# A change to a kernel

A Trainium2 kernel in raw Bass. Each change is traced through the code before it is run; then its result is given, and at the end why.

## The inputs

From the reference program:

~~~python
D_MODEL = 1024
BATCH = 1
SEQ = 4096
DEPTH = 1
N_MEM = 256
D_MIX = D_MODEL
D_GLA = D_MIX // 2
GLA_HEADS = 4
GLA_DK = (D_GLA // 2) // GLA_HEADS
GLA_DV = D_GLA // GLA_HEADS
GLA_RANK = 16
GLA_NORMALIZER = 16.0
CHUNK = 64
D_POOL = D_MIX // 4
POOL_WINDOWS = (2, 4, 8, 16)
POOL_GROUP = D_POOL // len(POOL_WINDOWS)
D_MEM = D_MIX - D_GLA - D_POOL
MEM_HEADS = 4
MEM_DH = D_MEM // MEM_HEADS
EPS = 1e-6
SPLIT_SIZES = (
    GLA_HEADS * GLA_DK,
    GLA_HEADS * GLA_DK,
    D_GLA,
    GLA_RANK,
    D_GLA,
    D_POOL,
    D_POOL,
    D_MEM,
    D_MEM,
)
D_IN = int(sum(SPLIT_SIZES))
SPLIT_IDX = [int(i) for i in np.cumsum(SPLIT_SIZES)[:-1]]
kernel_name = "hybrid_gla_pool_memxattn_block"
_drawn_inputs = setup_inputs
def setup_inputs(seed: int = 0) -> dict:
    key = jax.random.key(seed)
    ks = jax.random.split(key, 14)
    f = jnp.float32
    return {
        "x": jax.random.normal(ks[0], (BATCH, SEQ, D_MODEL), f),
        "mem": jax.random.normal(ks[1], (BATCH, N_MEM, D_MODEL), f),
        "norm_g": 1.0 + 0.02 * jax.random.normal(ks[2], (D_MODEL,), f),
        "w_in": jax.random.normal(ks[3], (D_MODEL, D_IN), f) * D_MODEL ** -0.5,
        "w_gk_up": jax.random.normal(ks[4], (GLA_RANK, GLA_HEADS * GLA_DK), f) * GLA_RANK ** -0.5,
        "b_gk": 0.01 * jax.random.normal(ks[5], (GLA_HEADS * GLA_DK,), f),
        "gla_norm_g": 1.0 + 0.02 * jax.random.normal(ks[6], (GLA_DV,), f),
        "pool_w": jax.random.normal(ks[7], (len(POOL_WINDOWS), POOL_GROUP, POOL_GROUP), f) * POOL_GROUP ** -0.5,
        "pool_scale": 1.0 + 0.02 * jax.random.normal(ks[8], (D_POOL,), f),
        "mem_norm_g": 1.0 + 0.02 * jax.random.normal(ks[9], (D_MODEL,), f),
        "w_mem_kv": jax.random.normal(ks[10], (D_MODEL, 2 * D_MEM), f) * D_MODEL ** -0.5,
        "w_out": jax.random.normal(ks[11], (D_MIX, D_MODEL), f) * D_MIX ** -0.5,
        "final_g": 1.0 + 0.02 * jax.random.normal(ks[12], (D_MODEL,), f),
    }
def setup_inputs(seed=0):
    import zlib
    import numpy as np
    out = dict(_drawn_inputs(seed))
    spreads = {}
    factors = {'norm_g': 3.26,
     'b_gk': 52.401,
     'gla_norm_g': 194.51,
     'pool_scale': 110.64,
     'mem_norm_g': 63.144,
     'final_g': 24.219}
    for name, (base, spread) in spreads.items():
        noise = np.random.default_rng([zlib.crc32(name.encode()), seed]).standard_normal(out[name].shape)
        drawn = base * np.exp(spread * noise) if base else spread * noise
        out[name] = __import__('jax').numpy.asarray(drawn.astype(out[name].dtype))
    for name, factor in factors.items():
        out[name] = (out[name] * factor).astype(out[name].dtype)
    return out
~~~

## The kernel

This version passes the check below. Parts that the changes do not touch are left out, as marked.

~~~python
from contextlib import ExitStack
import numpy as np
import concourse.bass as bass
from concourse import mybir
ALU = mybir.AluOpType
ACT = mybir.ActivationFunctionType
AX = mybir.AxisListType
F32 = mybir.dt.float32
F16 = mybir.dt.float16
I32 = mybir.dt.int32
BF16 = mybir.dt.bfloat16
P = 128
D = 1024
KT = D // P
TB = 256
NT = TB // P
CHUNK = 64
# ... lines 18 to 20 left out
DV = 128
RANK = 16
NPAIR = HEADS // 2
NMEM = 256
MT = NMEM // P
HALO = 16
EPS = 1e-6
# ... lines 28 to 41 left out
O_X, O_XS, O_MIX, O_T, O_U, O_QB = 0, 8192, 24576, 32768, 41216, 43392
O_KD, O_KE, O_V, O_GATE, O_MHL = 47488, 49536, 51584, 55680, 63872
O_KAB, O_ST, O_S, O_Y, O_QM, O_SG, O_TP, O_END = 72064, 76160, 80256, 85376, 89472, 91520, 95616, 103808
QK, GV, UM, GG, PM = range(5)
# ... lines 46 to 49 left out
WO_SLOT = ((7, 0, 1, 2), (6, 3, 4, 5))
# ... lines 51 to 76 left out
def x_base(n):
    if isinstance(n, int) and n <= WHOLE:
        return 2 * n
    return XPARTS * n - 4 * WHOLE
# ... lines 81 to 86 left out
def hybrid_block(nc, xt, x, memt, w_qk, w_v, w_qm, w_g, w_p, w_ut, w_gk_up, vecs, pool_w, counts, w_mem, w_out,
                 final_g, out):
    NB = xt.shape[0]
    ctx = ExitStack()
    with ctx:
        def sb(name, shape, dt):
            return ctx.enter_context(nc.sbuf_tensor(name, shape, dt))
        def sem(name):
            return ctx.enter_context(nc.semaphore(name))
        wres = sb("wres", [P, 2 * NPROD, 2 * 4 * 256], F16)
        wv = sb("wv", [P, 2, KT, 512], F16)
        ring = sb("ring", [P, SLOTS, 2 * 4 * 256], F16)
        wlr = sb("wlr", [P, KT, 2 * RANK], F16)
# ... lines 100 to 105 left out
        fg = sb("fg", [P, D], F32)
# ... lines 107 to 111 left out
        eps = sb("eps", [P, 2], F32)
        sca = sb("sca", [P, 88], F32)
# ... lines 114 to 116 left out
        psum_p = sb("psum_p", [P, 8], F32)
        rsum = sb("rsum", [P, 8], F32)
        wmx = sb("wmx", [P, KT], F32)
        small = sb("small", [P, 16], F32)
# ... lines 121 to 126 stand in the diff
            ap = arena[:, off // 4:(off + size) // 4]
            if dt != F32:
                ap = ap.bitcast(dt)
            if len(shape) == 2:
                ap = ap.rearrange("p (a b) -> p a b", b=shape[1])
            if len(shape) == 3:
                ap = ap.rearrange("p (a b c) -> p a b c", b=shape[1], c=shape[2])
            if len(shape) == 4:
                ap = ap.rearrange("p (a b c d) -> p a b c d", b=shape[1], c=shape[2], d=shape[3])
            return ap
        gg_d = nc.dram_tensor("gate_parts", (P, NPROD + 1, 2048), F16).ap()
        pm_d = nc.dram_tensor("side_parts", (P, NPROD + 1, 2048), F16).ap()
        fold_d = nc.dram_tensor("fold_parts", (P, KT, 256), F32).ap()
        wo_d = nc.dram_tensor("out_parts", (P, 2, 4, 2, 2, 512), F16).ap()
        xb = view(O_X, [KT, TB], F32)
        xs = view(O_XS, [2, 2, 4, 512], F16)
        mixed = view(O_MIX, [KT, TB], F32)
        sq = view(O_MIX, [KT, TB], F32)
        ta = view(O_T, [2, TB], F32)
        tm = view(O_T + 2048, [2, TB], F32)
        tb = view(O_T + 4096, [2, TB], F32)
        te = view(O_T + 6144, [2, TB], F32)
        lrs = view(O_KE, [TB], F32)
# ... lines 150 to 155 stand in the diff
        qb = view(O_QB, [NPAIR, 2, TB], F32)
        kd = view(O_KD, [NPAIR, TB], F32)
        ke = view(O_KE, [NPAIR, TB], F32)
        osq = [view(o, [2, TB], F32) for o in (O_KD, O_KE)]
        v = view(O_V, [NT, 512], F32)
        gate = view(O_GATE, [KT, TB], F32)
        mhl = view(O_MHL, [2, KT, TB], F16)
        pt = view(O_XS + 8192, [NPAIR, 8, TB], F16)
        ket = view(O_KAB, [NT, HEADS, DK], F32)
        sT = view(O_ST, [NT, 2 * NPAIR, P], F32)
        S = view(O_S, [NC + 1, NPAIR, P], F32)
        yb = view(O_Y, [D], F32)
# ... lines 168 to 172 left out
        shadow = view(O_SG, [D], BF16)
        rqk = view(O_KAB, [KT, 512 + RANK], F32)
        rv = view(O_GATE, [KT, 512], F32)
        free16 = wres[:, 4:8, :].rearrange("p s c -> p (s c)")
        rum = free16.bitcast(F32).rearrange("p (k c) -> p k c", k=KT)
# ... lines 178 to 181 left out
        memb = rf[:, 0:2048].rearrange("p (k m) -> p k m", k=KT)
        wmraw = rf[:, 2048:6144].rearrange("p (k m) -> p k m", k=KT)
        wut = rf[:, 6144:8192].rearrange("p (k m) -> p k m", k=KT)
# ... lines 185 to 208 left out
        wo = [[ring[:, s, :].rearrange("p (r k c) -> p r k c", r=2, k=2) for s in half] for half in WO_SLOT]
# ... lines 210 to 240 left out
        bank = [ctx.enter_context(nc.psum_tensor(f"bank{i}", [P, 512], F32)) for i in range(8)]
# ... lines 242 to 249 left out
        def col(n):
            return sca[:, n:n + 1]
        sw, iw, sc_in = sca[:, 0:5], sca[:, 8:13], sca[:, 16:21]
        s_o, i_o, s_m, i_m, sc_q, sc_out, e_tmp, m_tmp = (col(n) for n in range(24, 32))
        s_vk, i_vk, e_vk, m_vk = (sca[:, n:n + 2] for n in (32, 34, 36, 38))
        s_v, s_k, i_v, i_k = (col(n) for n in (32, 33, 34, 35))
        sc_ms, sc_neg, s_g, i_g, e_g, m_g, sc_x, g_top = (col(n) for n in range(40, 48))
        gx = sca[:, 48:56]
        e_w, m_w, w_top, qm_s = sca[:, 56:61], sca[:, 64:69], sca[:, 72:82], sca[:, 82:83]
        all_w = [bank[b][:, g:g + 1] for g, b in ((QK, 7), (GV, 7), (UM, 5), (GG, 2), (PM, 5))]
        all_g, all_vk, all_o = bank[5][:, 7:8], bank[2][:, 8:10], bank[7][:, 16:24]
        scale = {QK: (sc_q, sc_in[:, QK:QK + 1]), UM: (sc_in[:, UM:UM + 1], qm_s),
                 GG: (sc_in[:, GG:GG + 1], sc_in[:, GG:GG + 1]), PM: (sc_in[:, PM:PM + 1], sc_in[:, PM:PM + 1])}
        c_out = {QK: (qtmp, kd), UM: (ub[:, :, HALO:], qtmp), GG: (gate[:, 0:2, :], gate[:, 2:4, :]),
                 PM: (gate[:, 4:6, :], gate[:, 6:8, :])}
        d_vec, d_late, d_up, d_mem, d_wut, d_x, d_res, d_store = (
            sem(n) for n in ("d_vec", "d_late", "d_up", "d_mem", "d_wut", "d_x", "d_res", "d_store"))
        d_slot = [sem(f"d_slot{s}") for s in range(SLOTS)]
        d_kept, d_fold, d_fg, d_new, d_new0, d_raw = (
            sem(n) for n in ("d_kept", "d_fold", "d_fg", "d_new", "d_new0", "d_raw"))
        d_tile = [sem(f"d_tile{n}") for n in range(STAGES + 1)]
        d_wot = [sem(f"d_wot{n}") for n in range(4)]
        d_wqk, d_wv, d_wqm, d_wg, d_wp = (sem(n) for n in ("d_wqk", "d_wv", "d_wqm", "d_wg", "d_wp"))
        built, ident_ok, zeroed, kept, mem_sq, mem_sum, mem_ms, mem_rs, mem_n = (
            sem(n) for n in ("built", "ident_ok", "zeroed", "kept", "mem_sq", "mem_sum", "mem_ms", "mem_rs",
                             "mem_n"))
        mem_kv, fold_done, fold_out = (sem(n) for n in ("mem_kv", "fold_done", "fold_out"))
        max_in, w_sq, w_tot, tops, o_sq2 = (sem(n) for n in ("max_in", "w_sq", "w_tot", "tops", "o_sq2"))
        g_ready, w_scaled, kv_scaled, o_scaled = (sem(n) for n in ("g_ready", "w_scaled", "kv_scaled", "o_scaled"))
        hi_vk, lo_vk, hi_o, lo_o, hi_wv, lo_wv, hi_lr, lo_lr = (
            sem(n) for n in ("hi_vk", "lo_vk", "hi_o", "lo_o", "hi_wv", "lo_wv", "hi_lr", "lo_lr"))
        hi_c, lo_c, cb_ok = (sem(n) for n in ("hi_c", "lo_c", "cb_ok"))
        pe_f = {QK: sem("pe_qk"), UM: sem("pe_um"), GG: sem("pe_gg"), PM: sem("pe_pm")}
        cp = {QK: sem("cp_qk"), UM: sem("cp_um"), GG: sem("cp_gg"), PM: sem("cp_pm")}
        ad = {QK: sem("ad_qk"), UM: sem("ad_um"), GG: sem("ad_gg"), PM: sem("ad_pm")}
        qm_hi, qm_lo = (sem(n) for n in ("qm_hi", "qm_lo"))
        pe_lr, pe_logit, pe_v, pe_out, pe_ket, pe_sc, pe_ms, pe_st, pe_rb = (
            sem(n) for n in ("pe_lr", "pe_logit", "pe_v", "pe_out", "pe_ket", "pe_sc", "pe_ms", "pe_st", "pe_rb"))
        pe_pt, pe_o, pe_msq, pe_pv = (sem(n) for n in ("pe_pt", "pe_o", "pe_msq", "pe_pv"))
        lr_out, sp_ok, ex_ok, v_out, gate_out, y_nm, x_sq = (
            sem(n) for n in ("lr_out", "sp_ok", "ex_ok", "v_out", "gate_out", "y_nm", "x_sq"))
        ket_out, p_exp, p_hi, rb_st, x_hi, o_sq, o_st, m_hi = (
            sem(n) for n in ("ket_out", "p_exp", "p_hi", "rb_st", "x_hi", "o_sq", "o_st", "m_hi"))
        z_ok, gk_ok, b_ok, bl_ok, q_ok, dec_ok, kd_ok, ke_ok, pooled, y_add, y_ok = (
            sem(n) for n in ("z_ok", "gk_ok", "b_ok", "bl_ok", "q_ok", "dec_ok", "kd_ok", "ke_ok", "pooled",
                             "y_add", "y_ok"))
        sT_ok, max_ok, nmax_ok, rs_ok, s_ok, pt_out, xn_ok, og_ok, mix_g, mix_m, mix_p, mmax_ok, m_lo = (
            sem(n) for n in ("sT_ok", "max_ok", "nmax_ok", "rs_ok", "s_ok", "pt_out", "xn_ok", "og_ok",
                             "mix_g", "mix_m", "mix_p", "mmax_ok", "m_lo"))
# ... lines 299 to 304 stand in the diff
            step(1, False, True, False)
            step(2, False, False, False)
            step(3, False, False, False)
            with eng.Fori(WHOLE, NB - 1) as i:
                step(i, False, False, False)
            step(NB - 1, False, False, True)
            tail(NB)
        def is_whole(i):
            return isinstance(i, int) and i < WHOLE
        def makes_gates(i):
            return isinstance(i, int) and i == WHOLE - 2
        def makes_queries(i):
            return isinstance(i, int) and i == WHOLE - 1
# ... lines 318 to 326 left out
        def _(sp):
# ... lines 328 to 384 left out
            def residual(j, t):
                if isinstance(j, int) and j == 0 and t == 0:
                    sp.wait_ge(lo_o, KT)
                else:
                    sp.wait_ge(d_store, (j * NT + t) * 16)
                sp.dma_start(yb, x[bass.ds(j * TB + t * P, P), :]).then_inc(d_res, 16)
            def store(j, t):
                sp.wait_ge(y_ok, j * NT + t + 1)
                sp.dma_start(out[bass.ds(j * TB + t * P, P), :], yb).then_inc(d_store, 16)
            def step(i, first, second, last):
                if not last:
                    sp.wait_ge(x_hi, x_base(i + 1))
# ... lines 397 to 402 stand in the diff
                    sp.wait_ge(lo_wv, 2)
                    sp.wait_ge(lo_c, LATER[QK] + 4)
                    sp.wait_ge(lo_lr, 1)
                    for n in range(STAGES):
# ... lines 407 to 414 left out
                    for n in range(2 * STAGES, KT):
# ... lines 416 to 419 left out
                if is_whole(i):
                    if second:
                        for k in range(KT):
# ... lines 423 to 443 left out
                else:
# ... lines 445 to 448 left out
                    residual(i - 1, 0)
# ... lines 450 to 457 left out
                store(i - 1, 0)
                residual(i - 1, 1)
                if second or makes_gates(i):
                    sp.wait_ge(pe_out, 4 * i - 1)
                    whole_in(GG, gg_d, (0, 1, 2))
                    whole_in(PM, pm_d, (3,))
                    sp.wait_ge(pe_out, 4 * i)
                    whole_in(GG, gg_d, (3,))
                    whole_in(PM, pm_d, (0, 1, 2))
                elif not last:
                    sp.wait_ge(pe_out, 4 * i - 1)
                    gates_in((0, 1, 2))
                    sides_in((0,))
                    sp.wait_ge(pe_out, 4 * i)
# ... lines 472 to 481 stand in the diff
            def rms_sum(n):
                pe.wait_ge(sq_add, 3 * (n + 1))
                nc.tensor.matmul(bank[3][:, 0:TB], ones[:, :], sq[:, 0, :], start=True, stop=True).then_inc(pe_rb, 1)
            def total(g):
                pe.wait_ge(w_sq, 2 * (g + 1))
                nc.tensor.matmul(all_w[g], ones[:, :], w_top[:, 2 * g:2 * g + 1], start=True, stop=False)
                nc.tensor.matmul(all_w[g], ones[:, :], w_top[:, 2 * g + 1:2 * g + 2], start=False,
# ... lines 489 to 492 left out
            def memory_kv():
                pe.wait_ge(d_mem, 32)
                pe.wait_ge(mem_n, KT)
                for j in range(2):
                    for k in range(KT):
                        mm = nc.tensor.matmul(bank[6][:, j * NMEM:(j + 1) * NMEM], wmraw[:, k, j * P:(j + 1) * P],
                                              memb[:, k, :], start=k == 0, stop=k == KT - 1)
                mm.then_inc(mem_kv, 1)
                pe.wait_ge(lr_out, 1)
                rms_sum(1)
                for j in range(MT):
                    for k in range(KT):
                        mm = nc.tensor.matmul(bank[7][:, j * 256:(j + 1) * 256], memb[:, k, j * P:(j + 1) * P],
                                              wmraw[:, k, 256:512], start=k == 0, stop=k == KT - 1)
                mm.then_inc(mem_kv, 1)
            def fold_pool():
                pe.wait_ge(d_wut, 16)
                pe.wait_ge(d_up, 32)
                for n in range(KT // 2):
                    if n >= 2:
                        pe.wait_ge(fold_out, n - 1)
                    for k in (2 * n, 2 * n + 1):
                        for g in range(2):
                            mm = nc.tensor.matmul(bank[4 + 2 * (n % 2)][:, (k % 2) * 256 + g * P:(k % 2) * 256 + g * P + P],
# ... lines 517 to 523 left out
            def split(ap, tiles, parts):
                last = (tiles - 1, 2)
                for k in range(tiles):
                    for n, (a, b) in enumerate(((0, 0), (0, 1), (1, 0))):
                        lhs, rhs = parts(k, a, b)
                        mm = nc.tensor.matmul(ap, lhs, rhs, start=k == 0 and n == 0, stop=(k, n) == last)
                return mm
            def whole(i, g, row, b):
                for j in range(2):
                    ap = bank[b][:, j * TB:(j + 1) * TB]
                    for k in range(KT):
# ... lines 535 to 540 left out
                        for n, (p, r) in enumerate(((0, 0), (0, 1), (1, 0))):
                            mm = nc.tensor.matmul(ap, whole_parts[g][c][:, p, k % 4, j * P:(j + 1) * P],
# ... lines 543 to 545 left out
            def product(i, g, c, b, name):
# ... lines 547 to 556 left out
                for j in range(2):
                    ap = region(g, name)[:, j * P:(j + 1) * P]
                    for k in range(4):
                        for n, (p, r) in enumerate(((0, 0), (0, 1), (1, 0))):
                            mm = nc.tensor.matmul(ap, w[:, p, k, j * P:(j + 1) * P], x_part(r, b)[:, k, :],
# ... lines 562 to 564 left out
            def phase(i, g, n):
# ... lines 566 to 570 left out
                for c, b, name in PHASES[n]:
                    mm = product(i, g, c, b, name)
# ... lines 573 to 576 left out
            def out_proj(j, n, arrived=None):
                t, h = n // 2, n % 2
                if n == 0:
                    pe.wait_ge(m_hi, j + 1)
                    pe.wait_ge(m_lo, j + 1)
                if n >= 2:
                    pe.wait_ge(y_add, 4 * j + n + 3)
                if arrived is not None and t == 0:
                    for s in WO_SLOT[h]:
                        pe.wait_ge(d_slot[s], 16 * loads("out", arrived, s))
                split(bank[h][:, :], KT, lambda k, p, r: (mhl[:, p, k, t * P:(t + 1) * P],
                                                          wo[h][k // 2][:, r, k % 2, :])).then_inc(pe_out, 1)
# ... lines 589 to 591 left out
            def bank_free(i, first, b):
                if first:
                    return
                pe.wait_ge(y_add, 4 * i - 1 + b)
            def step(i, first, second, last):
# ... lines 597 to 717 left out
                for t in range(NT):
                    for p in range(NPAIR):
                        n = t * NPAIR + p
                        for odd in range(2):
                            for h in range(2):
                                r = slice(64 * h, 64 * h + 64)
                                c = slice((2 * t + odd) * CHUNK, (2 * t + odd + 1) * CHUNK)
                                mm = nc.tensor.matmul(bank[6 + h][64 * odd:64 * odd + 64, n * CHUNK:(n + 1) * CHUNK],
# ... lines 726 to 728 left out
                def mem_scores(n):
# ... lines 730 to 736 left out
                    for h in range(2):
                        for r in range(2):
                            mm = nc.tensor.matmul(bank[b][:, h * NMEM:(h + 1) * NMEM], qst[:, p, h, t * P:(t + 1) * P],
                                                  kst[:, p, h, r, :], start=r == 0, stop=r == 1)
                    mm.then_inc(pe_ms, 1)
                def states(t):
                    for p in range(NPAIR):
                        for odd in range(2):
                            for e in range(2):
                                rows, h = slice(64 * odd, 64 * odd + 64), 2 * p + e
                                n = t * NPAIR + p
                                mm = nc.tensor.matmul(bank[5 - odd][64 * e:64 * e + 64, n * DV:(n + 1) * DV],
# ... lines 749 to 751 left out
                def turn_p(n, b):
                    pe.wait_ge(p_hi, 4 * i + n + 1)
                    pe.wait_ge(p_lo, 4 * i + n + 1)
                    for h in range(2):
                        for m in range(MT):
                            for r in range(2):
                                j = (h * MT + m) * 2 + r
                                mm = nc.tensor.transpose(b16[b][:, j * P:(j + 1) * P],
                                                         phl[n % 2][:, r, h, m * P:(m + 1) * P], ident16[:, :])
                    mm.then_inc(pe_pt, 1)
                def head_out(p, b):
# ... lines 763 to 769 left out
                    for c in range(NC):
                        mm = nc.tensor.matmul(o3[:, :, c * CHUNK:(c + 1) * CHUNK], S[:, c, p, :],
# ... lines 772 to 818 left out
                for p in range(NPAIR):
                    for m in range(MT):
                        for n, (a, b) in enumerate(((0, 0), (0, 1), (1, 0))):
                            for h in range(2):
                                c = (2 * p + h) * 64
                                mm = nc.tensor.matmul(bank[2][64 * h:64 * h + 64, p * TB:(p + 1) * TB],
                                                      vm[:, a, m, c:c + 64], pt[:, p, (h * MT + m) * 2 + b, :],
                                                      start=m == 0 and n == 0, stop=m == MT - 1 and n == 2)
                mm.then_inc(pe_pv, 1)
                if last:
                    head_ms(0)
                    head_ms(1)
                    quarter(3)
                else:
                    quarter(3)
                    head_ms(0)
# ... lines 835 to 844 stand in the diff
        @block.scalar
        def _(act):
            act.dma_start(vec[:, 0:26], vecs).then_inc(d_vec, 16)
            act.dma_start(pwb, pool_w).then_inc(d_up, 16)
# ... lines 849 to 851 left out
            def mem_squares():
                act.wait_ge(d_mem, 32)
                act.wait_ge(xn_ok, 2)
                nc.scalar.activation(msq, memb, ACT.Square).then_inc(mem_sq, 1)
            def mem_rstd():
                act.wait_ge(mem_ms, 1)
                nc.scalar.activation(rmem, bank[2][:, 0:NMEM], ACT.Ln, bias=eps[:, 0:1],
                                     scale=1.0 / D).then_inc(mem_rs, 1)
                act.wait_ge(mem_rs, 1)
                nc.scalar.activation(rmem, rmem, ACT.Exp, scale=-0.5).then_inc(mem_rs, 1)
            def sum_squares(g, count):
# ... lines 863 to 866 left out
                for h in range(2):
                    if h:
                        act.wait_ge(w_sq, 2 * g + 1)
                    nc.scalar.activation(shade[g], ap[h], ACT.Square,
                                         accum_out=w_top[:, 2 * g + h:2 * g + h + 1]).then_inc(w_sq, 1)
            def squares(n):
                act.wait_ge(d_x, 16 * (n + 1))
                nc.scalar.activation(sq, xb, ACT.Square).then_inc(x_sq, 1)
# ... lines 875 to 895 left out
            def weights_hi(g, chunks):
                act.wait_ge(w_scaled, g + 1)
                for c in chunks:
                    nc.scalar.activation(whole_parts[g][c][:, 0, :, :], block_of(g, c // 2, c % 2), ACT.Copy,
                                         scale=sw[:, g:g + 1]).then_inc(hi_c, 1)
# ... lines 901 to 918 left out
            def values_hi():
                act.wait_ge(kv_scaled, 1)
                nc.scalar.activation(vm[:, 0, :, :], vraw, ACT.Copy, scale=s_v).then_inc(hi_vk, 1)
                for h in range(2):
                    r = slice(64 * h, 64 * h + 64)
                    for half in range(2):
                        nc.scalar.activation(kst[64 * half:64 * half + 64, :, h, 0, :], kraw[r, :, :], ACT.Copy,
                                             scale=s_k[r, :]).then_inc(hi_vk, 1)
# ... lines 927 to 932 left out
            def tile_square(k):
# ... lines 934 to 936 left out
                nc.scalar.activation(shadow, stage[k % STAGES], ACT.Square, scale=o_gain[:, k:k + 1],
                                     accum_out=wmx[:, k:k + 1]).then_inc(o_sq2, 1)
            def out_hi(k):
# ... lines 940 to 945 left out
                nc.scalar.activation(wot[k % 4][:, :, 0, :], stage[n].rearrange("p (h c) -> p h c", h=2),
                                     ACT.Copy, scale=o_gain[:, k:k + 1]).then_inc(hi_o, 1)
            def early_copies(i, g):
                act.wait_ge(pe_f[g], 3 * i + 1)
                nc.scalar.activation(tp[LANE[g]][0], region3(g, "a"), ACT.Copy, scale=scale[g][0]).then_inc(cp[g], 1)
                nc.scalar.activation(tp[LANE[g]][1], region3(g, "b"), ACT.Copy, scale=scale[g][1]).then_inc(cp[g], 1)
            def second_copy(i, g):
                act.wait_ge(pe_f[g], 3 * i + 2)
                nc.scalar.activation(tp[LANE[g]][2], region3(g, "a"), ACT.Copy, scale=scale[g][0]).then_inc(cp[g], 1)
            def third_copy(i, g):
                act.wait_ge(pe_f[g], 3 * i + 3)
                nc.scalar.activation(tp[LANE[g]][0], region3(g, "a"), ACT.Copy, scale=scale[g][1]).then_inc(cp[g], 1)
# ... lines 958 to 960 left out
            x_plain(0)
            act.wait_ge(w_scaled, QK + 1)
            nc.scalar.activation(wlr[:, :, 0:RANK], rqk[:, :, 512:], ACT.Copy, scale=sw[:, QK:QK + 1]).then_inc(hi_lr, 1)
            weights_hi(QK, range(4))
# ... lines 965 to 972 stand in the diff
            def norm_y(j, t):
                act.wait_ge(y_add, 4 * (j + 1) + 2 * t + 2)
                act.wait_ge(pe_ms, 4 * (j + 1))
                nc.scalar.activation(junk, yb, ACT.Square, accum_out=ysum[:, 0:1]).then_inc(y_nm, 1)
                act.wait_ge(y_nm, 6 * j + 3 * t + 1)
                nc.scalar.activation(yr[:, 1:2], ysum[:, 0:1], ACT.Ln, bias=eps[:, 0:1],
                                     scale=1.0 / D).then_inc(y_nm, 1)
                act.wait_ge(y_nm, 6 * j + 3 * t + 2)
                nc.scalar.activation(yr[:, 0:1], yr[:, 1:2], ACT.Exp, scale=-0.5).then_inc(y_nm, 1)
            def step(i, first, second, last):
# ... lines 983 to 985 left out
                nc.scalar.activation(lrs[:, :], bank[3][:, 0:TB], ACT.Copy,
                                     scale=sc_in[:, QK:QK + 1]).then_inc(lr_out, 1)
                if not first and not second:
                    norm_y(i - 2, 1)
# ... lines 990 to 993 left out
                elif is_whole(i):
# ... lines 995 to 1040 left out
                def v_copy(t):
# ... lines 1042 to 1046 left out
                    nc.scalar.activation(v[:, t, :], bank[t][:, :], ACT.Copy,
                                         scale=sc_in[:, GV:GV + 1]).then_inc(v_out, 1)
# ... lines 1049 to 1151 left out
                def p_exp_of(n):
                    act.wait_ge(max_ok, 4 * i + n + 1)
                    nc.scalar.activation(nm[:, 2 * n:2 * n + 2], mx[:, 2 * n:2 * n + 2], ACT.Copy,
                                         scale=sc_neg).then_inc(nmax_ok, 1)
# ... lines 1156 to 1162 left out
                    for h in range(2):
                        a = nc.scalar.activation(pr[n % 2][:, h, :], bank[2 + n % 2][:, h * 256:(h + 1) * 256], ACT.Exp,
                                                 bias=nm[:, 2 * n + h:2 * n + h + 1], scale=sc_ms,
                                                 accum_out=psum_p[:, 2 * n + h:2 * n + h + 1])
                    a.then_inc(p_exp, 1)
                def p_hi_of(n):
# ... lines 1169 to 1171 left out
                    for h in range(2):
                        a = nc.scalar.activation(phl[n % 2][:, 0, h, :], pr[n % 2][:, h, :], ACT.Copy,
                                                 scale=rsum[:, 2 * n + h:2 * n + h + 1])
                    a.then_inc(p_hi, 1)
                def raw_gate(n):
                    if first:
# ... lines 1178 to 1181 left out
                        nc.scalar.activation(whole_out[g][n % 2], row_of(0, g, n % 2), ACT.Copy,
                                             scale=scale[g][n % 2]).then_inc(cp[g] if n % 2 == 0 else ad[g], 4)
# ... lines 1184 to 1203 left out
                if not first:
                    norm_y(i - 1, 0)
# ... lines 1206 to 1211 left out
                for p, b in ((0, 5), (1, 4)):
                    act.wait_ge(pe_o, 2 * i + p + 1)
                    nc.scalar.activation(osq[p], bank[b][:, :].rearrange("p (a t) -> p a t", a=2),
                                         ACT.Square).then_inc(o_sq, 1)
                if first:
                    tile_square(5)
                if not last and not is_whole(i + 1):
                    x_mixed(i + 1, SG3)
                    x_mixed(i + 1, SG1)
                for p in range(NPAIR):
                    act.wait_ge(pe_msq, 2 * i + p + 1)
                    nc.scalar.activation(osq[p], bank[6 + p][:, :].rearrange("p (a t) -> p a t", a=2), ACT.Ln,
                                         bias=eps[:, 0:1], scale=1.0 / DV).then_inc(o_st, 1)
                    act.wait_ge(o_st, 4 * i + 2 * p + 1)
                    nc.scalar.activation(osq[p], osq[p], ACT.Exp, scale=-0.5).then_inc(o_st, 1)
                if first:
                    act.wait_ge(cp[PM], 4)
                    silu(1, PM)
                    nc.scalar.preload_act_table_set(EXP_LN)
# ... lines 1231 to 1242 stand in the diff
            nc.vector.memset(keep[:, :], 1.0).then_inc(kept, 1)
            dve.wait_ge(kept, 1)
            nc.vector.memset(keep[:, 0:TB:CHUNK], 0.0).then_inc(kept, 1)
            steps = [0]
# ... lines 1247 to 1250 left out
            def exponents(src, s, inv, m_tmp=m_tmp, e_tmp=e_tmp):
                after(nc.vector.tensor_scalar(m_tmp, src, TINY, None, ALU.max))
                after(nc.vector.tensor_scalar(e_tmp.bitcast(I32), m_tmp.bitcast(I32), EXP_MASK, None, ALU.bitwise_and))
                nc.vector.tensor_scalar(s.bitcast(I32), e_tmp.bitcast(I32), -1.0, SCALE_FIELD, ALU.mult, ALU.add)
                after(nc.vector.tensor_scalar(inv.bitcast(I32), e_tmp.bitcast(I32), INV_FIELD, None, ALU.add))
            def root_exponents(src, s, inv, m_tmp=m_tmp, e_tmp=e_tmp):
# ... lines 1257 to 1259 left out
                nc.vector.tensor_scalar(s.bitcast(I32), e_tmp.bitcast(I32), -1.0, ROOT_SCALE, ALU.mult, ALU.add)
                after(nc.vector.tensor_scalar(inv.bitcast(I32), e_tmp.bitcast(I32), ROOT_INV, None, ALU.add))
            def weights_scale(g):
                c = slice(g, g + 1)
                dve.wait_ge(w_tot, TOTAL[g])
                root_exponents(all_w[g], sw[:, c], iw[:, c], m_w[:, c], e_w[:, c])
                nc.vector.tensor_scalar(sc_in[:, c], iw[:, c], sc_x, None, ALU.mult).then_inc(w_scaled, 1)
            def weights_lo(g, chunks):
                for c in chunks:
                    dve.wait_ge(hi_c, LATER[g] + c + 1)
                    w = whole_parts[g][c]
                    nc.vector.scalar_tensor_tensor(w[:, 1, :, :], block_of(g, c // 2, c % 2), sw[:, g:g + 1],
                                                   w[:, 0, :, :], ALU.mult, ALU.subtract).then_inc(lo_c, 1)
# ... lines 1273 to 1302 left out
            def add_2(i, g):
# ... lines 1304 to 1306 left out
                nc.vector.scalar_tensor_tensor(cut(c_out[g][1], 0), region3(g, "d"), scale[g][1], tp[LANE[g]][0],
                                               ALU.mult, ALU.add).then_inc(ad[g], 1)
            def fold_rows(n0, signal):
                for n, half in enumerate((4, 2, 1)):
                    if n:
                        dve.wait_ge(signal, n0 + n)
                    nc.vector.tensor_tensor(sq[:, 0:half, :], sq[:, 0:half, :], sq[:, half:2 * half, :],
                                            ALU.add).then_inc(signal, 1)
            def normalise(n):
                dve.wait_ge(rb_st, 2 * n + 2)
                for k in range(KT):
                    a = nc.vector.scalar_tensor_tensor(xb[:, k, :], xb[:, k, :], gx[:, k:k + 1], sq[:, 1, :],
                                                       ALU.mult, ALU.mult)
                    if k % (KT // 2) == KT // 2 - 1:
                        a.then_inc(xn_ok, 1)
            dve.wait_ge(d_vec, 16)
            nc.vector.tensor_reduce(g_top, g_in, AX.X, ALU.max, apply_absolute_value=True).then_inc(tops, 1)
# ... lines 1324 to 1331 left out
            weights_scale(QK)
            dve.wait_ge(hi_lr, 1)
            nc.vector.scalar_tensor_tensor(wlr[:, :, RANK:], rqk[:, :, 512:], sw[:, QK:QK + 1], wlr[:, :, 0:RANK],
                                           ALU.mult, ALU.subtract).then_inc(lo_lr, 1)
            nc.vector.tensor_scalar(sc_q, sc_in[:, QK:QK + 1], QSCALE, None, ALU.mult).then_inc(g_ready, 1)
            nc.vector.memset(qm_s, 2.0 ** -QBITS).then_inc(g_ready, 1)
            weights_lo(QK, range(4))
            def mixed_scale(n):
                dve.wait_ge(m_all, n + 1)
                nc.vector.tensor_scalar(m_tmp, bank[6][:, 0:1], TINY, None, ALU.max).then_inc(m_st, 1)
                dve.wait_ge(m_st, 4 * n + 1)
                nc.vector.tensor_scalar(e_tmp.bitcast(I32), m_tmp.bitcast(I32), EXP_MASK, None,
                                        ALU.bitwise_and).then_inc(m_st, 1)
                dve.wait_ge(m_st, 4 * n + 2)
                nc.vector.tensor_scalar(i_m.bitcast(I32), e_tmp.bitcast(I32), INV_FIELD, None,
                                        ALU.add).then_inc(m_st, 1)
                nc.vector.tensor_scalar(s_m.bitcast(I32), e_tmp.bitcast(I32), -1.0, SCALE_FIELD, ALU.mult,
                                        ALU.add).then_inc(m_st, 1)
# ... lines 1350 to 1357 stand in the diff
            def add_rows(j, n):
                t, h = n // 2, n % 2
                if h == 0:
                    dve.wait_ge(d_res, 16 * (NT * j + t + 1))
                dve.wait_ge(sc_ok, j + 1)
                dve.wait_ge(pe_out, 4 * j + n + 1)
                c = slice(h * 512, (h + 1) * 512)
                nc.vector.scalar_tensor_tensor(yb[:, c], bank[h][:, :], sc_out, yb[:, c], ALU.mult,
                                               ALU.add).then_inc(y_add, 1)
            def norm_rows(j, t):
                if isinstance(j, int) and j == 0 and t == 0:
                    dve.wait_ge(d_fg, 16)
                dve.wait_ge(y_add, 4 * (j + 1) + 2 * t + 2)
                dve.wait_ge(y_nm, 6 * j + 3 * t + 3)
                nc.vector.scalar_tensor_tensor(yb, yb, yr[:, 0:1], fg[:, :], ALU.mult, ALU.mult).then_inc(y_ok, 1)
            for n in range(4):
                nc.vector.memset(nm[:, n:n + 1], 0.0).then_inc(y_add, 1)
            def step(i, first, second, last):
# ... lines 1376 to 1379 left out
                for j in range(2):
                    nc.vector.tensor_scalar(tm[:, j, :], bank[5][:, j * TB:(j + 1) * TB], b_gk[:, j:j + 1], None,
                                            ALU.add).then_inc(z_ok, 1)
# ... lines 1383 to 1607 left out
                def rows(n):
                    if not first:
                        add_rows(i - 1, n)
# ... lines 1611 to 1624 left out
                rows(0)
# ... lines 1626 to 1636 left out
                rows(1)
                state(2)
                pt_copy(1, 7)
                state(3)
                pt_copy(2, 6)
                if not first:
                    norm_rows(i - 1, 0)
# ... lines 1644 to 1650 stand in the diff
                dve.wait_ge(gate_out, 2 * (i + 1))
                dve.wait_ge(pooled, 4 * (i + 1))
                nc.vector.tensor_tensor(mixed[:, 4:6, :], ub[:, :, HALO:], gate[:, 4:6, :], ALU.mult).then_inc(mix_p, 1)
# ... lines 1654 to 1660 stand in the diff
                    head(1, 4)
# ... lines 1662 to 1680 stand in the diff
            nc.gpsimd.memset(ones[:, :], 1.0).then_inc(built, 1)
            nc.gpsimd.memset(eps[:, 0:1], EPS)
            nc.gpsimd.memset(eps[:, 1:2], 0.0)
            nc.gpsimd.memset(ident[:, :], 0.0).then_inc(ident_ok, 1)
            nc.gpsimd.memset(causal[:, :], 1.0).then_inc(ident_ok, 1)
# ... lines 1686 to 1693 left out
            def fold_rows(n0):
                for n, half in enumerate((4, 2, 1)):
                    if n:
                        pool.wait_ge(sq_add, n0 + n)
                    nc.gpsimd.tensor_tensor(sq[:, 0:half, :], sq[:, 0:half, :], sq[:, half:2 * half, :],
                                            ALU.add).then_inc(sq_add, 1)
            def x_plain(n):
                for k in range(2):
                    pool.wait_ge(x_hi, x_base(n) + k + 1)
                    ap = [xs[:, 0, r, 2 * k:2 * k + 2, :].rearrange("p b (k t) -> p k b t", k=4) for r in range(2)]
                    nc.gpsimd.tensor_tensor(ap[1], xb[:, 4 * k:4 * k + 4, :].rearrange("p k (b t) -> p k b t", b=2),
                                            ap[0], ALU.subtract).then_inc(x_lo, 1)
            def x_mixed(n, b):
                m = X_READY[b]
                pool.wait_ge(x_hi, x_base(n) + m)
                nc.gpsimd.tensor_tensor(x_part(1, b), sg[(m - 3) % 2], x_part(0, b), ALU.subtract).then_inc(x_lo, 1)
# ... lines 1710 to 1843 left out
~~~

## The check

Each version is built for the chip and then run in the instruction-level simulator with its race detector on. The run must end, and the outputs must be finite and agree with the reference within bounds. A version can fail by a data race, a semaphore race, a deadlock, NaN or inf, wrong values, a read of memory that it has not written, or a refusal by the build. The simulator fills memory that was never written with NaN and refuses most reads of bytes that still belong to an earlier tile.

## Change 1, to the kernel above

~~~diff
--- before.py
+++ after.py
@@ -121,6 +121,7 @@
         ysum, yr, mmax = small[:, 0:2], small[:, 2:4], small[:, 4:8]
         kvmax = small[:, 8:12]
         idle = small[:, 12:15]
+        last_sum, last_bias, last_root = small[:, 8:10], small[:, 10:11], small[:, 11:12]
         g_in, g_mem, b_gk, o_gain = vec[:, 0:8], vec[:, 8:16], vec[:, 16:18], vec[:, 18:26]
         def view(off, shape, dt):
             size = int(np.prod(shape)) * (2 if dt in (F16, BF16) else 4)
@@ -150,6 +151,7 @@
         s2 = view(O_T, [2, HALO + TB], F32)
         s4 = view(O_T + 2176, [2, HALO + TB], F32)
         junk = view(O_QM, [D], BF16)
+        yt = [view(O_X + 4096 * t, [D], F32) for t in range(NT)]
         pr = [view(O_T + 2048 * b, [2, NMEM], F32) for b in range(2)]
         phl = [view(O_T + 4096 + 2048 * b, [2, 2, NMEM], F16) for b in range(2)]
         ub = view(O_U, [2, HALO + TB], F32)
@@ -299,6 +301,8 @@
         w_sum, halo_ok, sq_add, p_lo, x_lo, m_all, s_carry, sg_ok = (
             sem(n) for n in ("w_sum", "halo_ok", "sq_add", "p_lo", "x_lo", "m_all", "s_carry", "sg_ok"))
         m_st, sc_ok, cut_ok = (sem(n) for n in ("m_st", "sc_ok", "cut_ok"))
+        d_tail = [sem(f"d_tail{t}") for t in range(NT)]
+        half_max, y_gain, y_end = (sem(n) for n in ("half_max", "y_gain", "y_end"))
         block = ctx.enter_context(nc.Block())
         def run_blocks(eng, step, tail):
             step(0, True, False, False)
@@ -397,6 +401,10 @@
                     sp.wait_ge(x_lo, x_base(i + 1))
                     sp.dma_start(xb, xt[i + 1] if isinstance(i, int) else xt[bass.ds(i + 1, 1)].rearrange(
                         "a p k t -> (a p) k t")).then_inc(d_x, 16)
+                else:
+                    sp.wait_ge(x_lo, x_base(NB))
+                    for t in range(NT):
+                        sp.dma_start(yt[t], x[(NB - 1) * TB + t * P:(NB - 1) * TB + (t + 1) * P, :]).then_inc(d_tail[t], 16)
                 if first:
                     sp.wait_ge(fold_out, 4)
                     sp.dma_start(fold_d, rum[:, :, 0:256]).then_inc(d_fold, 16)
@@ -472,10 +480,12 @@
                     gates_in((3, 4, 5, 6))
                 store(i - 1, 1)
             def tail(n):
-                for t in range(NT):
-                    residual(n - 1, t)
-                    store(n - 1, t)
-                sp.wait_ge(d_store, 16 * NT * n)
+                r = (n - 1) * TB
+                sp.wait_ge(y_end, 1)
+                sp.dma_start(out[r:r + P, :], yt[0]).then_inc(d_store, 16)
+                sp.wait_ge(y_end, 2)
+                sp.dma_start(out[r + P:r + TB, 512:], yt[1][:, 512:]).then_inc(d_store, 16)
+                sp.wait_ge(d_store, 16 * (NT * n + 1))
             run_blocks(sp, step, tail)
         @block.tensor
         def _(pe):
@@ -835,10 +845,17 @@
                     head_ms(1)
             def tail(n):
                 mix_sum(n - 1)
-                for b in range(4):
-                    if b < 2:
-                        bank_free(n, False, b)
-                    out_proj(n - 1, b)
+                for q, b in enumerate((4, 5, 2, 3)):
+                    t, h = q // 2, q % 2
+                    for k in range(KT):
+                        if q == 0 and k % 2 == 0:
+                            pe.wait_ge(m_hi, n + k // 2)
+                            pe.wait_ge(m_lo, n + k // 2)
+                        for j, (p, r) in enumerate(((0, 0), (0, 1), (1, 0))):
+                            mm = nc.tensor.matmul(bank[b][:, :], mhl[:, p, k, t * P:(t + 1) * P],
+                                                  wo[h][k // 2][:, r, k % 2, :], start=k == 0 and j == 0,
+                                                  stop=k == KT - 1 and j == 2)
+                    mm.then_inc(pe_out, 1)
             for i in range(NB):
                 step(i, i == 0, i == 1, i == NB - 1)
             tail(NB)
@@ -965,8 +982,6 @@
             sum_squares(GV, 16)
             def mixed_hi(n):
                 act.wait_ge(m_st, 4 * n + 4)
-                if isinstance(n, int) and n == NB - 1:
-                    act.wait_ge(pe_out, 4 * n)
                 if isinstance(n, int) and n == 0:
                     act.wait_ge(lo_o, KT)
                 nc.scalar.activation(mhl[:, 0, :, :], mixed, ACT.Copy, scale=s_m).then_inc(m_hi, 1)
@@ -1231,12 +1246,37 @@
                 if not last and not is_whole(i + 1):
                     x_mixed(i + 1, SG2)
                     x_mixed(i + 1, SG4)
-                if last:
-                    norm_y(i - 1, 1)
             def tail(n):
-                mixed_hi(n - 1)
-                norm_y(n - 1, 0)
-                norm_y(n - 1, 1)
+                act.wait_ge(m_st, 4 * n)
+                act.wait_ge(pe_out, 4 * (n - 1))
+                for k in range(0, KT, 2):
+                    nc.scalar.activation(mhl[:, 0, k:k + 2, :], mixed[:, k:k + 2, :], ACT.Copy, scale=s_m).then_inc(m_hi, 1)
+                norm_y(n - 2, 1)
+                added, norms = 4 * n, 6 * (n - 1)
+                act.wait_ge(y_add, added + 2)
+                nc.scalar.activation(junk, yt[0], ACT.Square, accum_out=ysum[:, 0:1]).then_inc(y_nm, 1)
+                act.wait_ge(y_nm, norms + 1)
+                nc.scalar.activation(yr[:, 1:2], ysum[:, 0:1], ACT.Ln, bias=eps[:, 0:1], scale=1.0 / D).then_inc(y_nm, 1)
+                act.wait_ge(y_nm, norms + 2)
+                nc.scalar.activation(yr[:, 0:1], yr[:, 1:2], ACT.Exp, scale=-0.5).then_inc(y_nm, 1)
+                act.wait_ge(y_add, added + 3)
+                act.wait_ge(y_nm, norms + 3)
+                nc.scalar.activation(junk[:, 0:512], yt[1][:, 0:512], ACT.Square,
+                                     accum_out=last_sum[:, 0:1]).then_inc(y_nm, 1)
+                act.wait_ge(y_add, added + 4)
+                nc.scalar.activation(junk[:, 512:], yt[1][:, 512:], ACT.Square,
+                                     accum_out=last_sum[:, 1:2]).then_inc(y_nm, 1)
+                act.wait_ge(y_nm, norms + 5)
+                act.wait_ge(y_gain, 1)
+                nc.scalar.activation(last_root, last_sum[:, 1:2], ACT.Ln, bias=last_bias, scale=1.0 / D).then_inc(y_nm, 1)
+                act.wait_ge(y_nm, norms + 6)
+                nc.scalar.activation(last_root, last_root, ACT.Exp, scale=-0.5).then_inc(y_nm, 1)
+                act.wait_ge(y_nm, norms + 7)
+                act.wait_ge(y_gain, 2)
+                nc.scalar.activation(yt[1][:, 0:512], yt[1][:, 0:512], ACT.Copy, scale=last_root).then_inc(y_nm, 1)
+                act.wait_ge(y_nm, norms + 8)
+                r = (n - 1) * TB + P
+                act.dma_start(out[r:r + P, 0:512], yt[1][:, 0:512]).then_inc(d_store, 16)
             run_blocks(act, step, tail)
         @block.vector
         def _(dve):
@@ -1350,8 +1390,6 @@
                 dve.wait_ge(m_st, 4 * n + 3)
                 nc.vector.tensor_scalar(sc_out, i_m, i_o, None, ALU.mult).then_inc(sc_ok, 1)
             def mixed_lo(n):
-                if isinstance(n, int) and n == NB - 1:
-                    norm_rows(n - 1, 1)
                 dve.wait_ge(m_hi, n + 1)
                 nc.vector.scalar_tensor_tensor(mhl[:, 1, :, :], mixed, s_m, mhl[:, 0, :, :], ALU.mult,
                                                ALU.subtract).then_inc(m_lo, 1)
@@ -1644,7 +1682,8 @@
                 pt_copy(3, 7)
                 if not last:
                     dve.wait_ge(xn_ok, 2 * (i + 2))
-                rows(2)
+                if not last:
+                    rows(2)
                 if first:
                     head(0, 5)
                     head(1, 4)
@@ -1654,7 +1693,12 @@
                 dve.wait_ge(pe_pv, i + 1)
                 nc.vector.scalar_tensor_tensor(mixed[:, 6:8, :], bank[2][:, :].rearrange("p (a t) -> p a t", a=2), i_v,
                                                gate[:, 6:8, :], ALU.mult, ALU.mult).then_inc(mix_m, 1)
-                if not last:
+                if last:
+                    dve.wait_ge(mix_p, i + 1)
+                    dve.wait_ge(mix_m, i + 1)
+                    nc.vector.tensor_reduce(mmax[:, 2:3], mixed[:, 4:8, :], AX.XY, ALU.max,
+                                            apply_absolute_value=True).then_inc(half_max, 1)
+                else:
                     rows(3)
                 if not first:
                     head(0, 5)
@@ -1662,19 +1706,47 @@
                 dve.wait_ge(mix_p, i + 1)
                 dve.wait_ge(mix_m, i + 1)
                 dve.wait_ge(mix_g, 2 * (i + 1))
-                nc.vector.tensor_reduce(mmax[:, 1:2], mixed, AX.XY, ALU.max,
-                                        apply_absolute_value=True).then_inc(mmax_ok, 1)
                 if last:
-                    rows(3)
-                elif not first:
-                    norm_rows(i - 1, 1)
+                    nc.vector.tensor_reduce(mmax[:, 3:4], mixed[:, 0:4, :], AX.XY, ALU.max,
+                                            apply_absolute_value=True).then_inc(half_max, 1)
+                    dve.wait_ge(half_max, 2)
+                    nc.vector.tensor_tensor(mmax[:, 1:2], mmax[:, 2:3], mmax[:, 3:4], ALU.max).then_inc(mmax_ok, 1)
+                    rows(2)
+                else:
+                    nc.vector.tensor_reduce(mmax[:, 1:2], mixed, AX.XY, ALU.max,
+                                            apply_absolute_value=True).then_inc(mmax_ok, 1)
+                    if not first:
+                        norm_rows(i - 1, 1)
             def tail(n):
                 mixed_scale(n - 1)
-                mixed_lo(n - 1)
-                for t in range(NT):
-                    add_rows(n - 1, 2 * t)
-                    add_rows(n - 1, 2 * t + 1)
-                    norm_rows(n - 1, t)
+                for k in range(0, KT, 2):
+                    dve.wait_ge(m_hi, n + k // 2)
+                    nc.vector.scalar_tensor_tensor(mhl[:, 1, k:k + 2, :], mixed[:, k:k + 2, :], s_m, mhl[:, 0, k:k + 2, :],
+                                                   ALU.mult, ALU.subtract).then_inc(m_lo, 1)
+                add_rows(n - 2, 3)
+                norm_rows(n - 2, 1)
+                dve.wait_ge(sc_ok, n)
+                added, norms = 4 * n, 6 * (n - 1)
+                for q, b in enumerate((4, 5, 2, 3)):
+                    t, c = q // 2, slice(512 * (q % 2), 512 * (q % 2) + 512)
+                    if q % 2 == 0:
+                        dve.wait_ge(d_tail[t], 16)
+                    dve.wait_ge(pe_out, 4 * (n - 1) + q + 1)
+                    nc.vector.scalar_tensor_tensor(yt[t][:, c], bank[b][:, :], sc_out, yt[t][:, c], ALU.mult,
+                                                   ALU.add).then_inc(y_add, 1)
+                    if q == 1:
+                        dve.wait_ge(y_add, added + 2)
+                        dve.wait_ge(y_nm, norms + 3)
+                        nc.vector.scalar_tensor_tensor(yt[0], yt[0], yr[:, 0:1], fg[:, :], ALU.mult,
+                                                       ALU.mult).then_inc(y_end, 1)
+                    if q == 2:
+                        dve.wait_ge(y_nm, norms + 4)
+                        nc.vector.tensor_scalar(last_bias, last_sum[:, 0:1], 1.0 / D, EPS, ALU.mult, ALU.add).then_inc(y_gain, 1)
+                        nc.vector.tensor_tensor(yt[1][:, 0:512], yt[1][:, 0:512], fg[:, 0:512], ALU.mult).then_inc(y_gain, 1)
+                dve.wait_ge(y_add, added + 4)
+                dve.wait_ge(y_nm, norms + 7)
+                nc.vector.scalar_tensor_tensor(yt[1][:, 512:], yt[1][:, 512:], last_root, fg[:, 512:], ALU.mult,
+                                               ALU.mult).then_inc(y_end, 1)
             run_blocks(dve, step, tail)
         @block.gpsimd
         def _(pool):
~~~

### Trace

1. The hunks in order.
- `last_sum`, `last_bias`, `last_root` alias `small[:, 8:12]`, which is `kvmax`.
- `yt[t]` covers O_X + 4096t.
- New semaphores are `d_tail`, `half_max`, `y_gain`, `y_end`.
- SP loads the last residual rows into `yt` early, and its tail stores from `yt`.
- The PE tail uses banks 4, 5, 2, 3, by K pairs.
- ACT splits `mixed_hi`, moves `norm_y(NB-2, 1)` into its tail and adds the half-row norm and a DMA.
- DVE drops `norm_rows` from `mixed_lo`, delays `rows(2)`, splits the maximum and moves quarter 3 of block NB-2 into the tail.

2. `yt` space: O_X spans 0 to 8192, and `yt[0]` is 0..4096 and `yt[1]` 4096..8192, exactly `xb`. Could the load overwrite a live `xb`? SP waits `x_lo >= x_base(NB)`. Pool increments `x_lo` for a mixed part only after `x_hi >= x_base(n) + m`, so the final low part follows the final high part. An ordinary trip waits at the same place for `x_base(i + 1)`, so this wait has the same form. The printed lines name no other view over O_X. Closed on the printed lines.

3. `small[:, 8:12]`: every new scalar is written before it is read. Square writes `last_sum`, DVE writes `last_bias`, and ACT Ln writes `last_root` before Exp. The `kvmax` uses belong to the setup. No uninitialised read follows.

4. PE counts, with n = NB. Earlier blocks leave `m_hi` and `m_lo` at NB-1. The four tail pieces raise each to NB..NB+3. PE waits `n + k // 2`, so k=0 needs NB, k=2 needs NB+1 and k=6 needs NB+3. These match. ACT first waits `pe_out >= 4 * (n - 1)`, so all quarters of NB-2 have finished reading `mhl`. Quarter 3 of NB-2 needs `y_add >= 4(NB-2)+6 = 4NB-2`, supplied by `rows(1)`, not by the delayed `rows(2)`. No cycle there.

5. Bank reuse: could banks 4, 5, 2 or 3 still have readers? PE waits for tail `m_hi`, which follows `m_st >= 4n`, which follows the DVE head and memory reads of 5, 4 and 2. ACT's own reads precede its tail. Bank 3's printed exponent read also precedes it. DVE in the tail reads bank 6 and bank 1, which these products do not write. Each group starts with `start` true at its first matmul and covers a full 2 KiB bank. Closed.

6. Maximum: `mixed[:, 4:8]` is reduced after `mix_p` and `mix_m`, and `mixed[:, 0:4]` after `mix_g`. `half_max` reaches 2 before the combining op reads `mmax[:, 2:4]`. All writers are covered.

7. Tail norms, with added = 4NB and norms = 6(NB-1). `add_rows(NB-2, 3)` brings `y_add` to 4 + 4(NB-2) + 4 = 4NB. `norm_y(NB-2, 1)` waits exactly that and ends `y_nm` at 6(NB-1). Quarters 0 and 1 give +1 and +2. ACT then makes `y_nm` +1, +2, +3, and DVE needs +3 for `yt[0]`. Quarter 2 gives `y_add` +3, the half square gives `y_nm` +4, and DVE then makes `y_gain` 1 and 2. Quarter 3 gives +4; the square, Ln and Exp give +5, +6 and +7; the copy gives +8. Both final writers of `yt[1]` wait for +7 or more and use disjoint columns. No deadlock.

8. `yr[:, 0:1]`: could ACT overwrite it while `norm_rows(n - 2, 1)` reads it? ACT waits `y_add >= added + 2`, incremented by DVE ops queued after that read. The Trainium skill describes the Vector queue as strict FIFO, and it says a next op does not start until the pipe empties unless it is not held. The passing code likewise signals only the last op of a group, as in `normalise`. This access is ordered by a later completion rather than its own.

9. Stores: NB-1 earlier blocks give 2(NB-1) DMAs, and the tail adds two on SP and one on ACT, 2NB+1 in all. SP waits `16 * (NT * n + 1)`, the full total, so no partial count is used. `store(NB-2, 1)` needs `y_ok` = 2(NB-1), made in the DVE tail.

10. The moved quarter and `sc_out`. `mixed_scale(n - 1)` now runs first, ending with `nc.vector.tensor_scalar(sc_out, i_m, i_o, None, ALU.mult).then_inc(sc_ok, 1)`, which brings `sc_ok` to n. Then `add_rows(n - 2, 3)` reads `sc_out`. Its guard is `dve.wait_ge(sc_ok, j + 1)` with j = n-2, that is `sc_ok >= n-1`, already true one block earlier. Its other guard, `pe_out >= 4(n-2)+4`, concerns PE. With h = 1 there is no `d_res` wait.

11. Does something between the write and the read order them? The low-part loop waits `m_hi` n..n+3. ACT produces those after `m_st >= 4n`, and the fourth `m_st` increment belongs to the `s_m` op issued before the `sc_out` write. So no `m_hi` value implies that the `sc_out` write has completed. DVE never waits `m_lo` itself. The wait `dve.wait_ge(sc_ok, n)` comes only after `add_rows` and `norm_rows`. The Trainium skill's Vector page states that the DRAIN does not make a same-engine read after write safe and asks for a semaphore. It also reports one intervening op removing the stale read on silicon; four stand here, so the bytes may be current, yet no semaphore edge exists. The kernel's own explicit same-engine waits around each scalar point to a detector that needs one.

12. The value also changes meaning. Block NB-2's quarter 3 was produced with block NB-2's `s_m`, but it is rescaled by the inverse for NB-1. Before the change `rows(3)` ran before the tail's `mixed_scale`. The scales are powers of two taken from a masked exponent, so equal exponents in both blocks would hide this; unequal ones would double or halve the product. The numbers are not fixed by the printed lines.

13. Weighing: counts, banks and `yt` close. The unguarded `sc_out` write and read is present on every schedule, whereas the wrong scale depends on the data. The forecast is a data race on `sc_out` between `mixed_scale(n - 1)` and `add_rows(n - 2, 3)`, with wrong values as the second possibility.

Verdict before the run: it fails with a data race (chance of passing: 24 in 100).

### Result

The version failed with a data race.

~~~text
RaceCondition: Single-core race (core 0)
READ(sca) without proper synchronization with prior op WRITE(sca) which is DVE instruction #1571, but this READ is only synchronized with DVE instructions through #1570.
Prior Instruction I-18576 : DVE TensorScalarPtr wait:S[m_st]>=63 out=[dt.float32@sca_set+29:[[88, 128], [1, 1]]] in=[dt.float32@sca_set+27:[[88, 128], [1, 1]], dt.float32@sca_set+25:[[88, 128], [1, 1]]] op0=AluOpType.mult reverse0=False op1=AluOpType.bypass reverse1=False apply_transpose=False is_tensor_scalar_addr=False is_scalar_tensor_tensor=False is_tensor_tensor_scan=False negate_second_output=False  update:S[sc_ok]++1
Current Instruction I-18587 : DVE TensorScalarPtr wait:S[pe_out]>=60 out=[dt.float32@arena_set+21856:[[25952, 128], [1, 512]]] in=[dt.float32@bank1_set:[[512, 128], [1, 512]], dt.float32@sca_set+29:[[88, 128], [1, 1]], dt.float32@arena_set+21856:[[25952, 128], [1, 512]]] op0=AluOpType.mult reverse0=False op1=AluOpType.add reverse1=False apply_transpose=False is_tensor_scalar_addr=False is_scalar_tensor_tensor=True is_tensor_tensor_scan=False negate_second_output=False  update:S[y_add]++1
~~~

## Trying a fix

Steps 10 and 11 found this fault: #1571 is the `sc_ok` write in `mixed_scale(15)`, waiting `m_st` 63, and the reader waiting `pe_out` 60 is `add_rows(14, 3)`. Deferring the last `sc_out` write also cures step 12's wrong scale.

~~~diff
--- before.py
+++ after.py
@@ -1388,4 +1388,6 @@
                 nc.vector.tensor_scalar(s_m.bitcast(I32), e_tmp.bitcast(I32), -1.0, SCALE_FIELD, ALU.mult,
                                         ALU.add).then_inc(m_st, 1)
+                if isinstance(n, int) and n == NB - 1:
+                    return
                 dve.wait_ge(m_st, 4 * n + 3)
                 nc.vector.tensor_scalar(sc_out, i_m, i_o, None, ALU.mult).then_inc(sc_ok, 1)
@@ -1726,4 +1728,6 @@
                 add_rows(n - 2, 3)
                 norm_rows(n - 2, 1)
+                dve.wait_ge(m_st, 4 * n)
+                nc.vector.tensor_scalar(sc_out, i_m, i_o, None, ALU.mult).then_inc(sc_ok, 1)
                 dve.wait_ge(sc_ok, n)
                 added, norms = 4 * n, 6 * (n - 1)
~~~

`add_rows(n - 2, 3)` now reads the old `sc_out`, whose `sc_ok` count it waits for. `norm_rows` waits for `y_add` 4n, so that read ends before the new write, and the existing `sc_ok` wait guards the later reads. `m_st` still reaches 4n and `sc_ok` n; no other engine is printed waiting on `sc_ok`, so no cycle is added. The remaining risk is a hidden fault in the split norm or in `yt`, which the first message could have masked. Chance of passing: 78 in 100.

The patched version passed the check.

The run confirms that the reported race is gone and that the moved `sc_out` write brings no further fault; the patched version was not run on a chip. The patch cures the fault: block n-2 reads its own scale. It gives up only the early `sc_out` write, which now follows `norm_rows(n - 2, 1)` and its `y_nm` wait. Placing `add_rows(n - 2, 3)` before `mixed_scale(n - 1)` is another mend the code shows; it was not run.

## Why change 1 failed

Two rules decide the case. A counting wait protects a read only if the count it asks for includes the increment of the write whose value is read, or one ordered after that write, and a shared scalar may be rewritten only after the previous block's last reader. Before the change `rows(3)` ran in the last step, ahead of `mixed_scale`, which kept both.

On a chip, a Vector read after write needs a semaphore by the Trainium skill's Vector page, though it also measured that one intervening operation removed the stale read, and four stand here. A landed write gives a wrong power-of-two factor if the two blocks' exponents differ. Harm therefore depends on data, not run.

The trace in hindsight. Steps 10 and 11 decided it: `sc_ok` >= n-1 is already true, and no `m_hi` value covers the `sc_out` write. Step 12 is false in "would double or halve the product": the factor is two to the difference of the exponents, which may exceed one. Its finding of the wrong block's scale holds. Step 2 on views over O_X and step 3 on `kvmax` rested on left-out lines; the pass of the patched version, which keeps both, settles them for the simulator. Whether the values would have failed stays not run.

To carry over. When a consumer of one block is moved past the next block's rewrite of a shared scalar, check that some wait orders it after the new write and also that the old value is not the one it needs; if it is, the rewrite must come after the read or go to another scalar.
